# A change to a kernel

A Trainium2 kernel in raw Bass. Each change is traced through the code before it is run; then its result is given, and at the end why.

## The inputs

From the reference program:

~~~python
D_MODEL = 1024
BATCH = 1
SEQ = 512
DEPTH = 2
DEC_BATCH = 8
DEC_SEQ = 8
PAST_LEN = 256
PAGE_SIZE = 128
N_MIXERS = 2
N_A_LAYERS = (DEPTH + 1) // 2
N_B_LAYERS = DEPTH // 2
A_HEADS = 8
A_KDIM = 128
A_VDIM = 256
A_QK_WIDTH = A_HEADS * A_KDIM
A_V_WIDTH = A_HEADS * A_VDIM
A_CHUNK = 32
B_GROUPS = ((128, 1), (512, 4), (2048, 16))
B_HEADS_PER_GROUP = 4
B_HEAD_DIM = 128
B_N_HEADS = len(B_GROUPS) * B_HEADS_PER_GROUP
B_WIDTH = B_N_HEADS * B_HEAD_DIM
B_QBLOCK = 128
ROPE_THETA = 10000.0
EPS = 1e-6
kernel_name = 'hgrn2_dilated_swa_adaln_decode_step'
_drawn_inputs = setup_inputs
def setup_inputs(seed: int = 0) -> dict:
    key = jax.random.key(seed)
    ks = jax.random.split(key, 24)
    nrm = jax.random.normal
    f32 = jnp.float32
    Hg, hd = B_HEADS_PER_GROUP, B_HEAD_DIM
    return {
        'x_prompt': nrm(ks[0], (BATCH, SEQ, D_MODEL), f32),
        'x_sample': nrm(ks[1], (DEC_BATCH, DEC_SEQ, D_MODEL), f32),
        'state_hgrn': 0.5 * nrm(ks[2], (N_A_LAYERS, DEC_BATCH, A_HEADS, A_KDIM, A_VDIM), f32),
        'cache_kv_w128': nrm(ks[3], (N_B_LAYERS, DEC_BATCH, min(128, PAST_LEN), 2, Hg, hd), f32),
        'cache_kv_w512': nrm(ks[4], (N_B_LAYERS, DEC_BATCH, min(512, PAST_LEN), 2, Hg, hd), f32),
        'cache_kv_w2048': nrm(ks[5], (N_B_LAYERS, DEC_BATCH, min(2048, PAST_LEN), 2, Hg, hd), f32),
        'c_prompt': nrm(ks[6], (BATCH, D_MODEL), f32),
        'c_sample': nrm(ks[7], (DEC_BATCH, D_MODEL), f32),
        'norm_w': 1.0 + 0.01 * nrm(ks[8], (DEPTH, D_MODEL), f32),
        'ada_w': 0.5 * D_MODEL ** -0.5 * nrm(ks[9], (DEPTH, D_MODEL, 3 * D_MODEL), f32),
        'ada_b': 0.01 * nrm(ks[10], (DEPTH, 3 * D_MODEL), f32),
        'a_lower_bounds': 0.1 * nrm(ks[11], (DEPTH, A_QK_WIDTH), f32),
        'a_w_in': D_MODEL ** -0.5 * nrm(ks[12], (N_A_LAYERS, D_MODEL, 2 * A_QK_WIDTH + 2 * A_V_WIDTH), f32),
        'a_b_f': 0.1 * nrm(ks[13], (N_A_LAYERS, A_QK_WIDTH), f32),
        'a_g_norm_w': 1.0 + 0.01 * nrm(ks[14], (N_A_LAYERS, A_VDIM), f32),
        'a_w_out': A_V_WIDTH ** -0.5 * nrm(ks[15], (N_A_LAYERS, A_V_WIDTH, D_MODEL), f32),
        'b_w_in': D_MODEL ** -0.5 * nrm(ks[16], (N_B_LAYERS, D_MODEL, 4 * B_WIDTH), f32),
        'b_q_norm_w': 1.0 + 0.01 * nrm(ks[17], (N_B_LAYERS, B_HEAD_DIM), f32),
        'b_k_norm_w': 1.0 + 0.01 * nrm(ks[18], (N_B_LAYERS, B_HEAD_DIM), f32),
        'b_w_out': B_WIDTH ** -0.5 * nrm(ks[19], (N_B_LAYERS, B_WIDTH, D_MODEL), f32),
    }
def setup_inputs(seed=0):
    import zlib
    import numpy as np
    out = dict(_drawn_inputs(seed))
    spreads = {}
    factors = {'cache_kv_w128': 5.913,
     'cache_kv_w512': 8.0,
     'cache_kv_w2048': 8.0,
     'norm_w': 5.781,
     'a_g_norm_w': 8.0,
     'b_q_norm_w': 8.0,
     'b_k_norm_w': 8.0,
     'a_b_f': 3.167}
    for name, (base, spread) in spreads.items():
        noise = np.random.default_rng([zlib.crc32(name.encode()), seed]).standard_normal(out[name].shape)
        drawn = base * np.exp(spread * noise) if base else spread * noise
        out[name] = __import__('jax').numpy.asarray(drawn.astype(out[name].dtype))
    for name, factor in factors.items():
        out[name] = (out[name] * factor).astype(out[name].dtype)
    return out
~~~

## The kernel

This version passes the check below. Parts that the changes do not touch are left out, as marked.

~~~python
from contextlib import ExitStack
import numpy as np
import concourse.bass as bass
from concourse import mybir
F32 = mybir.dt.float32
F32R = mybir.dt.float32r
U8 = mybir.dt.uint8
ALU = mybir.AluOpType
ACT = mybir.ActivationFunctionType
AX_X = mybir.AxisListType.X
P = 128
D = 1024
KD = D // P
TP = 512
DB, DS = 8, 8
TS = DB * DS
T = TP + TS
HT = T // 2
HP = TP // 2
HS = HP + TS
# ... lines 21 to 29 left out
BH, BHD = 12, 128
# ... lines 31 to 40 left out
def perm(ap):
    return ap.rearrange("p (i q r) -> p r q i", q=4, r=4)
def quarters(ap):
    return ap.rearrange("p (r q i) -> p r q i", r=4, q=4)
def constants():
# ... lines 46 to 60 left out
    half = BHD // 2
    inv = (np.float32(THETA) ** (-np.arange(half, dtype=np.float32) / np.float32(half))).astype(np.float32)
# ... lines 63 to 76 left out
    for g, (window, dil) in enumerate(WINDOWS):
# ... lines 78 to 97 left out
def program(nc, I, O):
    with ExitStack() as ctx:
        def sb(name, shape, dt=F32, stack=ctx):
            return stack.enter_context(nc.sbuf_tensor(name, shape, dt))
        def sem(name):
            return ctx.enter_context(nc.semaphore(name))
# ... lines 104 to 113 left out
        ident = sb("ident", [P, P])
# ... lines 115 to 128 left out
        PJ = ctx.enter_context(nc.psum_tensor("PJ", [P, 4, 512], F32))
        X = ctx.enter_context(nc.psum_tensor("X", [P, 4, 512], F32))
        ada_banks = (X[:, 3, :], PJ[:, 3, :])
        ada_t0 = X[:, 3, 0:16 * NC_].rearrange("p (m n) -> p m n", n=NC_)
        WARM = 12
        FIRST_ADA = ((0, X[:, 2, :]), (2, PJ[:, 3, :]), (1, X[:, 2, :]), (3, X[:, 0, :]))
# ... lines 135 to 173 left out
        prow_done, os_turned = sem("prow_done"), sem("os_turned")
# ... lines 175 to 186 left out
        zeros_done = sem("zeros_done")
# ... lines 188 to 190 left out
        def cols(w, k0, nk, c0, width):
            return w[k0 * P:(k0 + nk) * P, c0:c0 + width].rearrange("(k p) c -> p k c", p=P)
        def piece(key, w, k0, nk, c0, width, freed):
            stream.append((key, cols(w, k0, nk, c0, width), nk, width, freed))
        aw, ow, adaw = I["a_w_in"][0], I["a_w_out"][0], I["ada_w"]
        count = {"split": 0, "used": 0}
        def split_piece(key, w, k0, nk, c0, width, ticket):
            count["split"] += 1
            split_no[key] = (count["split"] - 1, ticket)
            piece(key, w, k0, nk, c0, width, (raw_split, count["split"]))
        def used_piece(key, w, k0, nk, c0, width):
            count["used"] += 1
            piece(key, w, k0, nk, c0, width, (raw_used, count["used"]))
# ... lines 204 to 255 left out
        index = {x[0]: n for n, x in enumerate(stream)}
# ... lines 257 to 262 left out
        def raw_of(key):
            n = index[key]
            nk, width = stream[n][2:4]
            return raw[:, n % RAWS, 0:nk * width].rearrange("p (k c) -> p k c", k=nk)
        def parts_of(key):
            i = split_no[key][0] % SPLITS
            nk, width = stream[index[key]][2:4]
            return [w[:, i, 0:nk * width].rearrange("p (k c) -> p k c", k=nk) for w in (w_hi, w_lo)]
# ... lines 271 to 296 left out
        def pj(t, n=HT):
            return PJ[:, 2 * (t % 2):2 * (t % 2) + 2, 0:n]
        def halves(ap):
            return ap.rearrange("p (e n) -> p e n", e=2)
        def project_T(t, key, ks=range(KD), cut=HT):
# ... lines 302 to 304 left out
            for k in ks:
                for i, (a, b) in enumerate(((wh, h_hi), (wh, h_lo), (wl, h_hi))):
                    for e in range(2):
                        n0, n1 = (0, cut) if e == 0 else (cut, T)
                        last = nc.tensor.matmul(PJ[:, 2 * s + e, 0:n1 - n0], a[:, k, :], b[:, k, n0:n1],
# ... lines 310 to 312 left out
        def row_passes(tile, k, wh, wl):
            rows = slice(tile * P, tile * P + P)
# ... lines 315 to 317 left out
        def project_rows(t, keys, tiles, out_of, between=None):
            begin(t)
            for tile in tiles:
                for k in range(KD):
# ... lines 322 to 324 left out
                    for i, (a, b) in enumerate(passes):
# ... lines 326 to 333 left out
        def add_halves(n, src, low, out):
# ... lines 335 to 338 left out
            nc.vector.tensor_tensor(out, *parts, ALU.add).then_inc(pj_read[1], 1)
        def project_ada(n, bank):
# ... lines 341 to 343 left out
            for k in range(KD):
                q = k % 4 * 32
                last = nc.tensor.matmul(PJ[q:q + 32, bank, n % 4 * P:n % 4 * P + P], scT[:, k, :], w[:, k, :],
# ... lines 347 to 365 left out
        def turn_ada_groups(c):
            nc.tensor.wait_ge(adr_done, c + 1)
            nc.tensor.wait_ge(ada_done, c)
            for q in range(4):
                last = nc.tensor.transpose(ada_banks[c // 11][:, q * P:(q + 1) * P], adr[:, q * P:(q + 1) * P], ident[:])
            last.then_inc(adt_done, 1)
        def read_ada(layer, m0, m1, src):
            nc.vector.tensor_tensor(ada[:, layer, m0:m1, :], src,
                                    adab[:, layer, m0:m1].unsqueeze(2).to_broadcast([P, m1 - m0, NC_]),
                                    ALU.add).then_inc(ada_done, 1)
        def read_ada_chunk(chain, c):
            nc.vector.wait_ge(adt_done, c + 1)
            groups = ada_banks[c // 11].rearrange("p (m q n) -> p m n q", q=4, n=32)
            chain(nc.vector.tensor_reduce(out=adsum[:], in_=groups[:, :, 0:NC_, :], axis=AX_X, op=ALU.add))
            read_ada(c // 6, c % 6 * 4, c % 6 * 4 + 4, adsum[:])
        def make_amp(layer, k0, k1):
            nc.vector.scalar_tensor_tensor(out=amp[:, k0:k1], in0=ada[:, layer, KD + k0:KD + k1, :], scalar=1.0,
                                           in1=normw[:, layer, k0:k1].unsqueeze(2).to_broadcast([P, k1 - k0, NC_]),
                                           op0=ALU.add, op1=ALU.mult).then_inc(amp_done, 1)
        def norm_pe(sq, k):
            pe = nc.tensor
            pe.wait_ge(n_sq, KD + k + 1)
            for e in range(2):
                last = pe.matmul(X[:, e, 0:HT], ones[:], sq[:, k % 2, e * HT:(e + 1) * HT],
# ... lines 390 to 393 left out
        def norm_square(xT, sq, k):
# ... lines 395 to 397 left out
            act.activation(sq[:, k % 2, :], xT[:, k, :], ACT.Square).then_inc(n_sq, 1)
        def second_norm_act(act, chain):
            act.wait_ge(n_ms, 5 + KD)
            chain(act.activation(halves(rn1[:]), X[:, 0:2, 0:HT], ACT.Ln, bias=eps[:, 0:1], scale=1.0 / D))
            act.activation(quarters(rnp[:, 0:TP]), perm(rn1[:, 0:TP]), ACT.Exp, scale=-0.5)
# ... lines 403 to 411 left out
        def amplify(m):
# ... lines 413 to 415 left out
            dve.tensor_scalar(quarters(xa[:, m, 0:TP]), perm(xT1[:, m, 0:TP]), amp[:, m, 0:1], None, ALU.mult)
            dve.tensor_tensor(seqs(xa[:, m, TP:T]), seqs(xT1[:, m, TP:T]),
                              amp[:, m, 1:].unsqueeze(2).to_broadcast([P, DB, DS]), ALU.mult).then_inc(n_xs, 1)
        def second_norm_dve(dve):
            def scale_x(k):
                dve.tensor_tensor(xa[:, k, :], xa[:, k, :], rnp[:], ALU.mult).then_inc(n_xr, 1)
            def low(k):
                dve.wait_ge(n_hx, KD + k + 1)
                dve.scalar_tensor_tensor(out=h_lo[:, k, 0:TP], in0=xa[:, k, 0:TP], scalar=ada[:, 1, k, 0:1],
                                         in1=h_hi[:, k, 0:TP].bitcast(F32), op0=ALU.add, op1=ALU.subtract).then_inc(n_lo, 1)
# ... lines 426 to 436 left out
            dve.tensor_tensor(xs, xs, ada[:, 1, 0:KD, 1:].unsqueeze(3).to_broadcast([P, KD, DB, DS]),
                              ALU.add).then_inc(n_hs, 1)
# ... lines 439 to 444 left out
        def x_turned(k):
            return PJ[:, 2 * (k % 2), :], PJ[:, 2 * (k % 2) + 1, 0:TS]
        def first_norm_pe(n):
# ... lines 448 to 453 left out
            for e in range(2):
                last = pe.matmul(X[:, e, 0:HT], ones[:], nsq[:, slot, e * HT:(e + 1) * HT], start=(n == 0), stop=(n == 4))
            last.then_inc(n_ms, 1)
        def first_pe(pe):
            pe.wait_ge(s_x[0], 32)
            for k in range(KD):
# ... lines 460 to 464 left out
                for t in range(CH):
                    pe.transpose(rows[:, t * P:(t + 1) * P], x_row[:, t, k * P:(k + 1) * P], ident[:])
                pe.transpose(seqs, x_row[0:TS, CH, k * P:(k + 1) * P], ident[0:TS, 0:TS]).then_inc(x_t, 1)
                if k == 3:
                    pe.wait_ge(par_in, 16 * len(PARAMS))
                    pe.transpose(X[:, 2, 0:NPAR], par_rows, ident[0:NPAR, 0:NPAR]).then_inc(par_t, 1)
# ... lines 471 to 496 left out
        def first_tickets(pe, k):
            pe.wait_ge(n_hx, k + 1)
            pe.wait_ge(n_lo, k + 1)
            for t in range(2):
                pe.wait_ge(raw_split, t + 1)
                wh, wl = parts_of(("w", 0, t))
                for i, (a, b) in enumerate(((wh, h_hi), (wh, h_lo), (wl, h_hi))):
                    for e in range(2):
                        last = pe.matmul(PJ[:, 2 * t + e, 0:HT], a[:, k, :], b[:, k, e * HT:(e + 1) * HT],
# ... lines 506 to 508 left out
        def first_act(act, chain):
            act.wait_ge(ones_done, 2)
            logs_and_exps()
            for k in range(KD):
# ... lines 513 to 515 left out
                act.activation(nsq[:, k % 4, :], xT[:, k, :], ACT.Square).then_inc(n_sq, 1)
# ... lines 517 to 519 left out
            chain(act.activation(halves(rn[:]), X[:, 0:2, 0:HT], ACT.Ln, bias=eps[:, 0:1], scale=1.0 / D))
# ... lines 521 to 534 left out
        def first_dve(dve, chain):
            def scale_x(k):
                dve.tensor_tensor(oz[:, k, 0:TP], xT[:, k, 0:TP], rn[:, 0:TP], ALU.mult).then_inc(n_xr, 1)
# ... lines 538 to 541 left out
            def amplitudes(half):
                k0, k1 = 4 * half, 4 * half + 4
                dve.wait_ge(adt_done, 2 * half + 2)
                read_ada(0, k0, k1, ada_t0[:, k0:k1])
                read_ada(0, KD + k0, KD + k1, ada_t0[:, KD + k0:KD + k1])
                dve.wait_ge(ada_done, 2 * half + 2)
                make_amp(0, k0, k1)
                dve.wait_ge(amp_done, half + 1)
# ... lines 550 to 552 left out
                dve.tensor_tensor(xs, xs, by(ada[:, 0, k0:k1, 1:]), ALU.add).then_inc(n_hs, 1)
            for k in range(KD):
                dve.wait_ge(x_t, k + 1)
                rows, seqs = x_turned(k)
                dve.tensor_copy(xT[:, k, 0:TP], rows)
                dve.tensor_copy(xT[:, k, TP:T], seqs).then_inc(x_sb, 1)
# ... lines 559 to 572 left out
            chain(dve.tensor_tensor(oz[:, 0:KD, TP:T], xT[:, :, TP:T],
# ... lines 574 to 583 left out
            chain(dve.tensor_tensor(lbr[:, 0], lb[:, 0], lb[:, 1], ALU.add))
            chain(dve.reciprocal(lbr[:, 1], lbr[:, 0]))
            chain(dve.tensor_tensor(lb[:, 0], lb[:, 0], lbr[:, 1], ALU.mult))
            chain(dve.tensor_scalar(lb[:, 1], lb[:, 0], -1.0, 1.0, ALU.mult, ALU.add))
# ... lines 588 to 598 left out
        xT = sb("xT0", [P, KD, T], stack=pro)
# ... lines 600 to 622 left out
        at = sb("at", [P, CH, P], stack=st)
# ... lines 624 to 669 left out
        def act_step(act, chain, h):
# ... lines 671 to 677 left out
            def z_sigmoid(h, j):
                act.wait_ge(pj_ready, ticket_w(h, 4 + j) + 1)
                act.activation(halves(oz[:, 2 * h + j, :]), pj(j), ACT.Sigmoid).then_inc(z_sig, 1)
# ... lines 681 to 685 left out
            if new:
# ... lines 687 to 692 left out
                act.activation(halves(q_[:, b]), pj(0), ACT.Sigmoid).then_inc(q_sig, 1)
# ... lines 694 to 710 left out
            if new:
# ... lines 712 to 714 left out
                act.activation(halves(fg[:]), pj(1), ACT.Sigmoid, bias=bf[:, h:h + 1]).then_inc(pj_read[1], 1)
# ... lines 716 to 723 left out
                act.activation(v_[:, b, 0:CH, :].rearrange("p c v -> p (c v)"),
                               PJ[:, 0:2, :].rearrange("p e n -> p (e n)"), ACT.Copy).then_inc(pj_read[0], 1)
# ... lines 726 to 736 left out
            if new:
# ... lines 738 to 740 left out
                low_half(h, PJ[:, 2, 0:ADV], v_low[:])
                act.wait_ge(raw_used, 4 + 4 * h)
                act.activation(adr[:], PJ[:, 3, :], ACT.Copy).then_inc(adr_done, 1)
# ... lines 744 to 757 left out
        def dve_gram(dve, chain, g, i):
# ... lines 759 to 761 left out
            for n in range(4 if i == 3 else 0):
                src = X[0:TS, 2, n * TS:(n + 1) * TS]
                if n == 0:
                    chain(dve.tensor_tensor(ats[:], src, ident[0:TS, 0:TS], ALU.mult))
# ... lines 766 to 768 left out
            if i == 0:
                ins = dve.tensor_tensor(at[:], src, ident[:].unsqueeze(1).to_broadcast([P, CH, P]), ALU.mult)
# ... lines 771 to 793 left out
        def dve_step(dve, chain, h):
# ... lines 795 to 802 left out
            def z_gate(h, j):
                dve.wait_ge(z_sig, 2 * h + j + 1)
                dve.tensor_tensor(halves(oz[:, 2 * h + j, :]), pj(j), halves(oz[:, 2 * h + j, :]),
                                  ALU.mult).then_inc(pj_read[j], 1)
            if new:
                dve.wait_ge(q_sig, h + 1)
                dve.tensor_tensor(halves(q_[:, b]), pj(0), halves(q_[:, b]), ALU.mult).then_inc(pj_read[0], 1)
# ... lines 810 to 829 left out
            if new:
                ahead(4)
                wait_read(dve, ticket_w(h, 1))
                chain(dve.tensor_scalar(fg[:], fg[:], lb[:, 1, h:h + 1], lb[:, 0, h:h + 1], ALU.mult, ALU.add))
                if h >= 2:
                    dve.wait_ge(lv_done, XS * (h - 1))
                dve.tensor_scalar(k_[:, b], fg[:], -1.0, 1.0, ALU.mult, ALU.add).then_inc(k_done, 1)
# ... lines 837 to 848 left out
            if new:
                dve.wait_ge(g_done, h + 1)
                dve.tensor_tensor_scan(b_[:], reset[:], fg[:], 0.0, ALU.mult, ALU.add).then_inc(b_done, 1)
# ... lines 852 to 872 left out
            if scan:
                dve.wait_ge(up_ready, g + 1)
                if g >= 1:
                    dve.wait_ge(sp_out, 16 * g)
                chain(dve.tensor_copy(sc[:, 0], X[:, 0, 0:ADV]))
                for c in range(1, CH):
                    ins = dve.scalar_tensor_tensor(out=sc[:, c], in0=sc[:, c - 1], scalar=dl[:, gb, c:c + 1],
                                                   in1=X[:, c // 2, c % 2 * ADV:(c % 2 + 1) * ADV],
                                                   op0=ALU.mult, op1=ALU.add)
                    if c < CH - 1:
                        chain(ins)
                ins.then_inc(up_read, 1)
            if new:
                dve_level(dve, h, 7)
                add_halves(h, PJ[:, 2, 0:ADV], v_low[:], v_[0:TS, b, CH, :])
                ahead(5, 6)
                z_gate(h, 0)
                ahead(7)
            def new_states(b0, ready, bank, read):
                dve.wait_ge(ready, g + 1)
                for i in range(4):
                    n = b0 + i % 2 + i // 2 * 4
                    ins = dve.scalar_tensor_tensor(out=s0[:, gb, n], in0=s0[:, gb, n],
                                                   scalar=dl[:, gb, CH + n:CH + n + 1],
                                                   in1=X[:, bank + i // 2, i % 2 * ADV:(i % 2 + 1) * ADV],
                                                   op0=ALU.mult, op1=ALU.add)
                ins.then_inc(read, 1)
            if scan:
                new_states(0, ua_ready, 2, ua_read)
            if new and h < AH - 1:
                z_gate(h, 1)
                ahead(8)
            if scan:
                new_states(2, ub_ready, 0, ub_read)
        def dve_residual(dve, chain, layer, t, m, xT, yg):
# ... lines 908 to 918 stand in the diff
            chain(dve.tensor_tensor(seqs(yg[:, s]), seqs(ys),
                                    ada[:, layer, 2 * KD + m, 1:].unsqueeze(2).to_broadcast([P, DB, DS]), ALU.mult))
            dve.tensor_tensor(xT[:, m, TP:T], xT[:, m, TP:T], yg[:, s], ALU.add).then_inc(pj_read[s], 1)
        def level_blocks(i):
            if i < 6:
                return ((0, P, 0, P),)
            L = LEVELS[i - 1]
            return tuple((x, x + L, x + L, x + 2 * L) for x in range(0, P, 2 * L))
        def pe_grams(pe, g, levels):
            b = g % 2
            for i in levels:
                pe.wait_ge(lv_done, XS * g + i)
                if i == 0:
                    pe.wait_ge(k_done, g + 1)
                    wait_read(pe, ticket_w(g, 0))
                    if g >= 1:
                        pe.wait_ge(ms_read, g)
                if i == 3 and g >= 1:
                    pe.wait_ge(fin_done, 2 * g)
                if i >= 2:
                    pe.wait_ge(gram_read, 8 * g + i - 1)
                pair = lambda n: (k_[:, b], q_[:, b]) if n == 0 else (qk[:, n - 1], qk[:, n - 1])
                left, right = pair(i)
                for n in range(4 if i == 3 else 0):
                    pe.matmul(X[0:TS, 2, n * TS:(n + 1) * TS], pair(n)[0][:, TP:T], pair(n)[1][:, TP:T],
                              start=True, stop=True)
                for c in range(CH):
                    for s0_, s1_, t0_, t1_ in level_blocks(i):
                        last = pe.matmul(X[s0_:s1_, i % 2, c * P + t0_:c * P + t1_], left[:, c * P + s0_:c * P + s1_],
                                         right[:, c * P + t0_:c * P + t1_], start=True, stop=True)
                last.then_inc(gram_ready, 1)
        def pe_states(pe, g):
            b = g % 2
            pe.wait_ge(gram_read, 8 * g + 8)
            pe.wait_ge(lv_done, XS * g + XS)
            for c in range(CH):
                pe.transpose(X[:, 3, c * P:(c + 1) * P], kh[:, c * P:(c + 1) * P], ident[:])
            pe.transpose(X[0:TS, 1, 0:P], kh[:, TP:T], ident[:]).then_inc(kt_ready, 1)
# ... lines 957 to 979 left out
        def pe_new_states(pe, g, b0, bank, ready):
            for i in range(2):
                for x in range(2):
                    r = slice(32 * x, 32 * x + 32)
# ... lines 984 to 997 left out
        def pe_step(pe, h):
# ... lines 999 to 1018 left out
            if new:
# ... lines 1020 to 1028 left out
                project_rows(ticket_w(h, 2), keys, range(CH),
                             lambda c: PJ[:, c // 2, c % 2 * ADV:(c % 2 + 1) * ADV], between)
# ... lines 1031 to 1039 left out
            if new:
                project_rows(ticket_w(h, 3), keys, [CH], lambda c: PJ[:, 2, 0:ADV])
                project_ada(19 + 4 * h, 3)
                project_T(ticket_w(h, 4), ("w", h, 4))
            if scan:
                pe.wait_ge(os_done, g + 1)
                pe_new_states(pe, g, 0, 2, ua_ready)
            if new:
                pe.wait_ge(adr_done, 5 + h)
                if h < AH - 1:
                    project_T(ticket_w(h, 5), ("w", h, 5))
            elif scan:
                out0_units(2)
            if scan:
                pe.wait_ge(up_read, g + 1)
                pe_new_states(pe, g, 2, 0, ub_ready)
                pe.wait_ge(ua_read, g + 1)
                for j in range(2):
                    for c in range(CH):
                        out = X[:, 2 + j, c * P:(c + 1) * P]
                        last = pe.matmul(out, v_[:, g % 2, c, j * P:(j + 1) * P], at[:, c], start=True, stop=(c == 0))
                        if c:
                            last = pe.matmul(out, sc[:, c - 1, j * P:(j + 1) * P], qe[:, g % 2, c * P:(c + 1) * P],
                                             start=False, stop=True)
                last.then_inc(op_ready, 1)
        def pe_out(pe, name, m, blocks):
            layer, nk = (0, 8) if name == "out0" else (1, 6)
            t = (OUT0, OUT1)[layer] + m
            for n in blocks:
                if n % nk == 0:
                    pe.wait_ge(raw_split, split_no[(name, m, n // nk)][0] + 1)
                if n == 0:
                    begin(t)
                if m == 0:
                    pe.wait_ge(ol_done, 2 * AH * layer + n + 1)
                wh, wl = parts_of((name, m, n // nk))
# ... lines 1076 to 1083 stand in the diff
        def o_hi(n):
            return h_flat[n // 8][:, n % 8 * T:(n % 8 + 1) * T]
        def oz_hi(n0, n1):
            act = nc.scalar
            act.wait_ge(pj_ready, OUT0)
            for n in range(n0, n1):
                act.wait_ge(fin_done, n + 1)
                act.activation(o_hi(n), oz[:, n, :], ACT.Copy).then_inc(oh_done, 1)
        def oz_lo(n0, n1):
            for n in range(n0, n1):
                nc.vector.wait_ge(oh_done, n + 1)
                nc.vector.tensor_tensor(oz_low[:, n, :], oz[:, n, :], o_hi(n).bitcast(F32),
                                        ALU.subtract).then_inc(ol_done, 1)
        def split_out(split, name, m):
            for key in ((name, m, 1), (name, m + 1, 0)):
                if m and key[1] < KD:
                    split(key)
        out0_done = [0]
        def out0_units(upto):
            pe_out(nc.tensor, "out0", 0, range(out0_done[0], upto))
            out0_done[0] = max(out0_done[0], upto)
        st2 = ExitStack()
        tail = oz[:].rearrange("p a b -> p (a b)")[:, BH * T:]
        tail_at = [0]
        def in_tail(*shape):
            n = int(np.prod(shape))
            ap = tail[:, tail_at[0]:tail_at[0] + n]
            tail_at[0] += n
            assert tail_at[0] <= (2 * AH - BH) * T
            names = "abcd"[:len(shape)]
            return ap.rearrange(f"p ({' '.join(names)}) -> p {' '.join(names)}", **dict(zip(names, shape))) \
                if len(shape) > 1 else ap
        tcos = sb("tcos", [P, CH + 1, 2, BHD], stack=st2)
        tsin = sb("tsin", [P, CH + 1, 2, BHD], stack=st2)
        ra = sb("ra", [P, 2 * 2 * BHD], stack=st2)
        sq_ = sb("sq_", [P, 2 * 2 * BHD], mybir.dt.bfloat16, stack=st2)
        rb = sb("rb", [P, 2 * 2 * BHD], stack=st2)
        rows = sb("rows", [P, 2, CH + 1, 2, BHD], stack=st2)
        qkT = sb("qkT", [P, 3, 2, T], stack=st2)
        vr = sb("vr", [P, 3, CH + 1, BHD], stack=st2)
        p0_all = sb("p0", [P, CH * TP], stack=st2)
        p0 = p0_all[:, 0:2 * TP].rearrange("p (t k) -> p t k", t=CH)
        swaps = p0_all[:, 3 * TP:3 * TP + 2 * P + 8]
        p12 = sb("p12", [P, 2, CH, P], stack=st2)
        pt = sb("pt", [P, CH, TP], stack=st2)
        kvc = sb("kvc", [P, KVS, DB, BHD], stack=st2)
        kcT = sb("kcT", [P, DB, P], stack=st2)
        pz = sb("pz", [P, 4, DB, 32], stack=st2)
        m12 = sb("m12", [P, 2, P], U8, stack=st2)
        MS = 4 * P + 3 * TS
        ps_ = in_tail(MS)
        ms_ = in_tail(MS // 4).bitcast(U8)[0:TS]
        pts = in_tail(3, TS)
        qs = in_tail(DB, 32)
        prow = in_tail(3, P)
        m0 = in_tail(2 * P // 4).bitcast(U8)
        stats = in_tail(2, 3, CH)
        nm, sm = stats[:, 0], stats[:, 1]
        nat = in_tail(2, CH)
        to_rows, to_nat = swaps[:, 0:P], swaps[:, P:2 * P]
        of_r, of_t = swaps[:, 2 * P:2 * P + 4], swaps[:, 2 * P + 4:2 * P + 8]
        swap_z, swap_t, cx0 = in_tail(8 * CH), in_tail(8 * CH), in_tail(CH)
        wx, cx = (in_tail(3, CH) for _ in range(2))
        mn, den = in_tail(CH), in_tail(CH)
        nms, sms, wxs, cxs = (in_tail(3) for _ in range(4))
# ... lines 1149 to 1154 stand in the diff
        cs_raw = pt_flat[:, 1024:1024 + 2 * (CH + 1) * 64].rearrange("p (s t c) -> p s t c", s=2, t=CH + 1)
        qkw = pt_flat[:, 512:512 + 2 * BHD].rearrange("p (s c) -> p s c", s=2)
        vt0 = pt_flat[:, 0:T]
        pt0 = pt_flat[:, 2 * TP:4 * TP].rearrange("p (s k) -> p s k", s=CH)
        masks_raw = p0_all
        n0, n12 = 2 * P, 2 * P
        masks = ((m0, masks_raw[:, 0:n0], I["c_mask0"]),
                 (m12[:].rearrange("p g k -> p (g k)"), masks_raw[:, n0:n0 + n12], I["c_mask12"]),
                 (ms_, masks_raw[0:TS, n0 + n12:n0 + n12 + MS], I["c_masks"]))
        xpark1 = nc.dram_tensor("xpark1", (P, KD * T), F32, kind="Internal").ap()
        st3 = ExitStack()
        xT2 = sb("xT2", [P, KD, T], stack=st3)
        yg2 = sb("yg2", [P, 2, TS], stack=st3)
        yr = sb("yr", [P, 2, CH + 1, P], stack=st3)
        st3.close()
        SCALE = BHD ** -0.5
        CACHES = ("cache_kv_w128", "cache_kv_w512", "cache_kv_w512", "cache_kv_w2048")
        TILE_AT = (0, TP - 320, TP - 192, TP)
        SEG = (0, 192, 512, MS)
        GROUP_OF = (0, 1, 1, 2)
        kv_total, kv_count = [], [0] * KVS
        def kv_tile(j, i):
            return (8 * j + i) % KVS
        def kv_load(sp, j, i):
            m, n, side = 8 * j + i, i % 4, i // 4
            if m == 0:
                sp.wait_ge(n_hx, 2 * KD + 1)
                sp.wait_ge(n_lo, 2 * KD + 1)
            if m >= KVS:
                jj, ii = divmod(m - KVS, 8)
                sp.wait_ge(*((kc_t, 4 * jj + ii + 1) if ii < 4 else (vc_used, jj + 1)))
            slot = m % KVS
            src = I[CACHES[n]][0, :, :, side, j, :].rearrange("b k c -> k b c")
            if n == 3:
                parts = [(kvc[16 * x:16 * x + 16, slot], src[x:PAST:16]) for x in range(DS)]
# ... lines 1190 to 1217 left out
        after = {}
# ... lines 1219 to 1234 left out
        def chunk_in(j, g, c):
# ... lines 1236 to 1238 left out
            elif j == 0 and g == 0:
                out = PJ[:, 2 * c:2 * c + 2, 0:256]
            else:
                out = PJ[:, bank, :].rearrange("p (t f) -> p t f", t=2)
            return out.rearrange("p t (s c) -> p t s c", s=2)
        def seq_rows(j, g):
            return X[:, 2, 0:256] if j == 0 and g == 0 else PJ[:, 2, 0:256]
# ... lines 1246 to 1293 left out
        def rope_pool(pool, j, g, c):
# ... lines 1295 to 1308 left out
            nc.gpsimd.tensor_tensor(out, out, ra[0:p, 0:n * 256], ALU.add).then_inc(rows_done, 1)
        def rows_k(pe, j, t, tile, kk, first):
            key = ("a", j, t + kk)
            pe.wait_ge(raw_split, split_no[key][0] + 1)
            for k in range(4):
                passes = row_passes(tile, 4 * kk + k, *parts_of(key))
                for i, (a, b) in enumerate(passes):
                    last = pe.matmul(PJ[:, tile // 2, tile % 2 * 256:tile % 2 * 256 + 256], a, b[:, k, :],
                                     start=(first and k == 0 and i == 0),
# ... lines 1318 to 1328 left out
        def pe_first_rows(pe):
# ... lines 1330 to 1332 left out
            def product(out, tile, k):
                passes = row_passes(tile, k, *parts[k // 4])
                for i, (a, b) in enumerate(passes):
# ... lines 1336 to 1338 left out
            for k in range(KD):
# ... lines 1340 to 1343 left out
                for tile in range(CH):
                    last = product(PJ[:, tile, 0:256], tile, k)
# ... lines 1346 to 1365 left out
        def pe_v0_rows(pe, j):
            wait_read(pe, ticket_a(j, 8))
            pe.wait_ge(s_mask, 3 * j + 1)
            for t in range(CH):
                pe.transpose(X[:, 0, t * P:(t + 1) * P], vt0[:, t * P:(t + 1) * P], ident[:])
            pe.transpose(X[0:TS, 1, 0:P], vt0[:, TP:T], ident[:]).then_inc(v0_t, 1)
        def pe_qkt(pe, j, g):
# ... lines 1373 to 1382 left out
            for s in range(2):
                for t in range(CH):
                    pe.transpose(X[:, s, t * P:(t + 1) * P], rows[:, w % 2, t, s, :], ident[:])
                last = pe.transpose(X[:, 2, s * TS:(s + 1) * TS], rows[0:TS, w % 2, CH, s, :], ident[0:TS, 0:TS])
# ... lines 1387 to 1404 left out
        def pe_kt(pe, j, n):
# ... lines 1406 to 1412 left out
            for b in range(DB):
                last = pe.transpose(X[:, b // 4, b % 4 * P:(b % 4 + 1) * P], kvc[:, kv_tile(j, n), b, :], ident[:])
            last.then_inc(kc_t, 1)
        def s_rows(g):
            return (PJ[0:TS, 3, 0:192], X[0:TS, 3, 0:320], X[0:TS, 2, 0:192])[g]
# ... lines 1418 to 1420 left out
        def pe_st(pe, j, n):
# ... lines 1422 to 1429 left out
            out = (PJ[:, 3], X[:, 3], X[:, 3], X[:, 2])[n]
# ... lines 1431 to 1449 left out
        def pe_pt0(pe, a):
            pe.wait_ge(p_scaled, 2 * a + 2)
            pe.wait_ge(kc_read, 4 * a + 4)
            for s in range(CH):
                for n in range(2 if s < CH - 1 else 1):
                    last = pe.transpose(X[:, s // 2, (s % 2 * 2 + n) * P:(s % 2 * 2 + n + 1) * P],
                                        p0[:, s + n, (1 - n) * P:(2 - n) * P], ident[:])
            last.then_inc(pt_ready, 1)
        def pe_pt12(pe, a, j):
# ... lines 1459 to 1462 left out
            for g in range(2):
                for r in range(CH):
                    last = pe.transpose(X[:, g, r * P:(r + 1) * P], p12[:, g, r, :], ident[:])
            last.then_inc(pt_ready, 1)
        def pe_pts(pe, a, j):
# ... lines 1468 to 1470 left out
            for n in range(4):
                pe.transpose(X[:, 2, n * TS:(n + 1) * TS], ps_[0:TS, TILE_AT[n]:TILE_AT[n] + P], ident[0:TS, 0:TS])
            for g in range(3):
                c0 = SEG[g + 1] - TS
                last = pe.transpose(X[0:TS, 2, (4 + g) * TS:(5 + g) * TS], ps_[0:TS, c0:c0 + TS], ident[0:TS, 0:TS])
            last.then_inc(pts_ready, 1)
        def pe_m(pe, a, g):
            if g == 0:
                pe.wait_ge(pt_read, 2 * a + 1)
                pe.wait_ge(ss_mask, 3 * a + 3)
                for t in range(CH):
                    for s in range(max(t - 1, 0), t + 1):
                        last = pe.matmul(X[:, 3, t * P:(t + 1) * P], vr[:, 0, s, :], pt0[:, s, (t - s) * P:(t - s + 1) * P],
                                         start=(s == max(t - 1, 0)), stop=(s == t))
            else:
                pe.wait_ge(pt_read, 2 * a + 2)
                pe.wait_ge(o_read, 3 * a + g)
                for r in range(CH):
                    last = pe.matmul(X[:, 3, r * P:(r + 1) * P], vr[:, g, r, :], pt[:, g - 1, r * P:(r + 1) * P],
                                     start=True, stop=True)
            last.then_inc(o_ready, 1)
        def pe_ms(pe, a, j):
            pe.wait_ge(pts_read, a + 1)
            if j < GH:
                pe.wait_ge(qkt_read, 3 * j + 3)
            for i in range(4, 8):
                pe.wait_ge(kv_in[kv_tile(a, i)], kv_value(a, i))
            for tiles in ((0, 3), (1, 2)):
                for half, n in enumerate(tiles):
                    if n != 2:
                        g, r = GROUP_OF[n], slice(TS * half, TS * half + TS)
                        pe.matmul(X[r, 2, g * P:(g + 1) * P], pts[0:TS, g, :], vr[0:TS, g, CH, :], start=True, stop=False)
                for i in range(4):
                    for half, n in enumerate(tiles):
                        g = GROUP_OF[n]
                        for x in range(2):
                            r0 = TS * half + 32 * x
                            last = pe.matmul(X[r0:r0 + 32, 2, g * P:(g + 1) * P], own(pz[:, n], 4 * x + i),
                                             kvc[:, kv_tile(a, 4 + n), 4 * x + i, :], start=(n == 2 and i == 0), stop=(i == 3))
# ... lines 1510 to 1518 stand in the diff
            for k in range(12 if j < GH - 1 else 8):
                if k == 9:
                    pe.wait_ge(ss_mask, 3 * j + 1)
                if j == 0 and k < 2:
                    if k == 0:
                        pe_first_rows(pe)
                elif k < 8 and k % 2 == 0:
                    pe_rows_01(pe, j, k)
                elif k < 8:
                    pe_rows_23s(pe, j, k - 1)
                else:
                    project_T(ticket_a(j, k), ("a", j, k), cut=HP if k == 8 else HT)
                if old:
                    if k == 0:
                        pe_st(pe, a, 3)
                        pe_swap(pe, 2 * a + 1, 0)
                    if k == 2:
                        pe_pt0(pe, a)
                    if k == 4:
                        pe_m(pe, a, 0)
                        pe_pt12(pe, a, j)
                        pe_pts(pe, a, j)
                    if k == 6:
                        pe_m(pe, a, 1)
                if k in (3, 5, 7):
                    pe_qkt(pe, j, (3, 5, 7).index(k))
                if old and k == 7:
                    pe_m(pe, a, 2)
                    pe_ms(pe, a, j)
                if k == 7:
                    pe_kt(pe, j, 0)
                if old and k == 7:
                    pe_turn(pe, a)
                if k == 8:
# ... lines 1553 to 1565 left out
        def pe_last(pe):
            j = GH - 1
            tickets = {k: (ticket_a(j, k), ("a", j, k)) for k in range(8, 12)}
            project_T(*tickets[8], cut=HP)
# ... lines 1570 to 1600 left out
        def act_attention(act, chain, j):
            a, old = j - 1, j > 0
            def qkt(g):
# ... lines 1604 to 1607 left out
                if g == 0:
                    for s in range(2):
                        act.activation(perm(qkT[:, 0, s, 0:TP]), quarters(X[:, s, :]), ACT.Copy)
# ... lines 1611 to 1614 left out
            def rows_out(a):
                act.wait_ge(vc_used, a + 1)
                act.activation(prow.rearrange("p g c -> p (g c)"), X[:, 2, 0:3 * P], ACT.Copy).then_inc(prow_done, 1)
# ... lines 1618 to 1644 left out
            def z_sigmoid(k):
                act.wait_ge(pj_ready, ticket_a(j, k) + 1)
                act.activation(halves(oz[:, (k - 9) * GH + j, :]), pj(k), ACT.Sigmoid).then_inc(za_sig, 1)
            def vt0_out():
# ... lines 1649 to 1651 left out
                for e in range(2):
                    act.activation(perm(vt0[:, 0:TP])[:, 2 * e:2 * e + 2],
                                   PJ[:, e, 0:HP].rearrange("p (r q i) -> p r q i", r=2, q=4), ACT.Copy)
                act.activation(vt0[:, TP:T], PJ[:, 1, HP:HS], ACT.Copy).then_inc(pj_read[0], 1)
# ... lines 1656 to 1665 left out
            def pts_out(a):
                act.wait_ge(pts_ready, a + 1)
                act.wait_ge(zeros_done, 2)
# ... lines 1669 to 1677 left out
            for k in range(12 if j < GH - 1 else 8):
# ... lines 1679 to 1682 left out
                elif 7 <= k <= 8:
                    if k == 7:
# ... lines 1685 to 1689 left out
                        for g in range(2):
                            ins = act.activation(vr[:, 1 + g, 0:CH, :], PJ[:, 0:2, :].rearrange(
# ... lines 1692 to 1695 left out
                        low_half(AH + 4 * j + 3, PJ[:, 2, 0:256], seq_sum)
# ... lines 1697 to 1764 left out
        def dve_attention(dve, chain, j):
            a, old = j - 1, j > 0
            def mask(g):
# ... lines 1768 to 1771 left out
                if g == 0:
                    for t0, t1, c0 in ((0, 1, P), (1, CH, 0)):
                        ins = dve.scalar_tensor_tensor(
                            out=p0[:, t0:t1, c0:], in0=m0[:, c0:].unsqueeze(1).to_broadcast([P, t1 - t0, 2 * P - c0]),
                            scalar=NEG, in1=X[:, t0:t1, c0:2 * P], op0=ALU.mult, op1=ALU.add)
                    parts = ((nat[:, 0, 0:1], p0[:, 0:1, P:]), (nat[:, 0, 1:CH], p0[:, 1:CH, :]))
                else:
                    x = p12[:, g - 1]
                    parts = ((nm[:, g], x),)
                    ins = dve.scalar_tensor_tensor(
                        out=x, in0=m12[:, g - 1, :].unsqueeze(1).to_broadcast([P, CH, P]), scalar=NEG,
                        in1=X[:, 1 + g, :].rearrange("p (r k) -> p r k", k=P), op0=ALU.mult, op1=ALU.add)
# ... lines 1784 to 1790 left out
            def mask_s(jj, g):
# ... lines 1792 to 1797 left out
                dve.scalar_tensor_tensor(out=x, in0=ms_[:, c0:c1], scalar=NEG, in1=s_rows(g),
                                         op0=ALU.mult, op1=ALU.add).then_inc(ss_mask, 1)
# ... lines 1800 to 1807 left out
            def factors(n, w, s, c, d):
                chain(dve.tensor_tensor(c, w, s, ALU.mult))
                chain(dve.tensor_tensor(d, c[:, 0], c[:, 1], ALU.add))
                chain(dve.tensor_tensor(d, d, c[:, 2], ALU.add))
                chain(dve.reciprocal(d, d))
                chain(dve.tensor_tensor(c, w, d.unsqueeze(1).to_broadcast([n, 3, d.shape[1]]), ALU.mult))
            def gate_o(a, g):
                dve.wait_ge(o_ready, 3 * a + g + 1)
                z, o = oz[:, g * GH + a, 0:TP], X[:, 3, :]
                if g == 0:
                    z, o = quarters(z), perm(o)
                dve.tensor_tensor(z, z, o, ALU.mult).then_inc(o_read, 1)
            def z_gate(k):
                dve.wait_ge(za_sig, 3 * j + k - 8)
                z = halves(oz[:, (k - 9) * GH + j, :])
# ... lines 1823 to 1840 left out
            def stats_out():
# ... lines 1842 to 1847 left out
                chain(dve.tensor_reduce(out=stats[:, :, 0, :].rearrange("p s r -> p r s"),
                                        in_=swap_t.rearrange("p (r s t) -> p r s t", r=4, s=2), axis=AX_X, op=ALU.add))
            def scale_p0(a):
# ... lines 1851 to 1856 left out
                chain(dve.tensor_reduce(out=cx0, in_=picked, axis=AX_X, op=ALU.add))
# ... lines 1858 to 1883 left out
            for k in range(12 if j < GH - 1 else 8):
# ... lines 1885 to 1890 left out
                elif k == 7:
                    add_halves(AH + 4 * j + 3, PJ[:, 2, 0:256], seq_sum, vr[0:TS, 1:3, CH, :])
# ... lines 1893 to 1974 left out
        def pe_y(pe, m):
# ... lines 1976 to 1979 left out
            for t in range(CH):
                pe.transpose(X[:, bank, t * P:(t + 1) * P], xT2[:, m, t * P:(t + 1) * P], ident[:])
            pe.transpose(X[0:TS, bank + 1, 0:P], xT2[:, m, TP:T], ident[:]).then_inc(y_t, 1)
# ... lines 1983 to 1989 left out
        def store_y(act, m):
            act.wait_ge(y_read, m + 1)
            f = slice(m * P, (m + 1) * P)
# ... lines 1993 to 1998 left out
        def _(sp):
            x_tiles = I["x_prompt"][0].rearrange("(t p) f -> p t f", p=P)
            sp.dma_start(ident[:], I["c_ident"]).then_inc(s_ident, 16)
# ... lines 2002 to 2010 left out
            for n, (key, src, nk, width, freed) in enumerate(stream):
# ... lines 2012 to 2018 left out
                if loads_of(src) == 2:
                    for x in range(2):
                        half = (dst[:, :, x * P:(x + 1) * P], src[:, :, x, :]) if width > P else (
                            dst[:, 3 * x:3 * x + 3, :], src[:, x])
                        sp.dma_start(*half).then_inc(raw_in[n % RAWS], 16)
                else:
                    sp.dma_start(dst, src).then_inc(raw_in[n % RAWS], 16)
                if key == ("w", 0, 2):
                    sp.wait_ge(x_sb, KD)
                    sp.dma_start(xpark, xT[:].rearrange("p k t -> p (k t)")).then_inc(parked, 16)
# ... lines 2029 to 2049 left out
                    wait_read(sp, OUT0 + 7)
                    sp.dma_start(xpark1, xT1[:].rearrange("p k t -> p (k t)")).then_inc(parked1, 16)
                for what, args in after.get(n, ()):
                    what(sp, *args)
                if key == ("out1", 1, 1):
                    sp.wait_ge(os1_read, GH)
                    sp.wait_ge(k_out[0], 80 * 6)
                    sp.wait_ge(k_out[1], 80 * 6)
                    sp.wait_ge(v_out, 192 * GH)
                    sp.dma_start(xT2[:].rearrange("p k t -> p (k t)"), xpark1).then_inc(unparked1, 16)
            for x in range(2):
                sp.wait_ge(y_out[x], 32 * (KD // 2))
        @block.gpsimd
        def _(pool):
            nc.gpsimd.memset(ones[:], 1.0).then_inc(ones_done, 1)
            nc.gpsimd.memset(eps[:], EPS).then_inc(ones_done, 1)
            nc.gpsimd.memset(scT[:], 0.0).then_inc(ones_done, 1)
            for n in range(3):
                s = n % 2 * 2
                pool.wait_ge(n_sq, 2 * n + 2)
                nc.gpsimd.tensor_tensor(nsq[:, s], nsq[:, s], nsq[:, s + 1], ALU.add).then_inc(sq_sum, 1)
            pool.wait_ge(n_ms, 5)
            nc.gpsimd.memset(qz[:], 0.0).then_inc(ones_done, 1)
            pool.wait_ge(ones_done, 4)
            pool.wait_ge(parked, 16)
            nc.gpsimd.tensor_tensor(twice[:], ident[:, 0:TS], ident[:, TS:P], ALU.add).then_inc(ones_done, 1)
            for h in range(AH + 1):
                if h < AH:
                    pool_scan(pool, h)
                if 1 <= h <= AH - 2:
                    pool.wait_ge(sq_done, h)
                    nc.gpsimd.tensor_tensor(sq0[:, 0], sq0[:, 0], sq0[:, 1], ALU.add).then_inc(sum_done, 1)
            pool.wait_ge(n_lo, 2 * KD + 1)
            pool.wait_ge(n_hx, 2 * KD + 1)
# ... lines 2084 to 2089 stand in the diff
                for g in range(3):
                    for c in range(3):
                        rope_pool(pool, j, g, c)
                for g in range(3):
                    pool.wait_ge(qkt_read, 3 * j + g + 1)
                    if j or g:
                        pool.wait_ge(st_ready, 4 * j + (0, 1, 3)[g])
                    nc.gpsimd.tensor_copy(qs[:, :, 0:DS], qkT[:, g, 0, TP:T].rearrange("p (b t) -> p b t", b=DB)).then_inc(qs_done, 1)
        @block.scalar
        def _(act):
            chain = Count(act, act_ch)
            act.dma_start(c_row[0:1, :], I["c_prompt"]).then_inc(s_c, 16)
            act.dma_start(c_row[1:NC_, :], I["c_sample"]).then_inc(s_c, 16)
            act.wait_ge(s_c, 32)
            act.activation(c_sg[:], c_row[:], ACT.Sigmoid).then_inc(c_sig, 1)
            row = 0
            for name, n in PARAMS:
                act.dma_start(par_rows[row:row + n, :], I[name].rearrange("l (m p) -> (l m) p", p=P)).then_inc(par_in, 16)
                row += n
            act.dma_start(fold[:], I["c_fold"]).then_inc(s_fold, 16)
            first_act(act, chain)
            split_hi(("w", 0, 2))
            for h in range(AH + 2):
                act_step(act, chain, h)
            logs_and_exps()
            for m in range(KD):
                split_out(split_hi, "out0", m)
                if m == KD - 1:
                    split_hi(("a", 0, 0))
                wait_read(act, OUT0 + m)
                norm_square(xT1, nsq1, m)
            second_norm_act(act, chain)
            act.wait_ge(parked1, 16)
            for j in range(GH):
# ... lines 2124 to 2168 left out
        def _(pe):
# ... lines 2170 to 2174 left out
            for k in range(KD):
                last = pe.transpose(X[:, 3, k * NC_:(k + 1) * NC_], c_sg[:, k * P:(k + 1) * P], ident[0:NC_, 0:NC_])
# ... lines 2177 to 2208 left out
    arrays, I, O = {}, {}, {}
# ... lines 2210 to 2213 left out
        I[name] = nc.dram_tensor(f"in_{name}_dram", a.shape, mybir.dt.from_np(a.dtype), kind="ExternalInput").ap()
# ... lines 2215 to 2219 left out
~~~

## The check

Each version is built for the chip and then run in the instruction-level simulator with its race detector on. The run must end, and the outputs must be finite and agree with the reference within bounds. A version can fail by a data race, a semaphore race, a deadlock, NaN or inf, wrong values, a read of memory that it has not written, or a refusal by the build. The simulator fills memory that was never written with NaN and refuses most reads of bytes that still belong to an earlier tile. The race detector takes semaphore waits and drains, with what follows from them, as order. Queue order serves between TensorE's matmuls and transposes, except in the row-tile case below; on another engine it does not order a compute instruction's write after an earlier compute instruction's read, whatever the distance. It also counts as data races, when nothing orders them, two engines on one PSUM bank and 32-partition quadrant, reads included; two matmuls from different row tiles of one tiling mode into one bank and quadrant; and two Pool instructions in which different Q7 cores both read or both write the same 16 partitions, the cores being counted from each operand's start partition. A wait on an engine's compute instruction covers its earlier compute instructions. Most reads of SBUF or PSUM bytes last written under another tensor's name are refused, padding included.

## Change 1, to the kernel above

~~~diff
--- before.py
+++ after.py
@@ -908,11 +908,14 @@
             s = t % 2
             dve.wait_ge(pj_ready, t + 1)
             gate = ada[:, layer, 2 * KD + m, 0:1]
-            y, ys, x = PJ[:, 2 * s:2 * s + 2, 0:HP], PJ[:, 2 * s + 1, HP:HS], xT[:, m, 0:TP]
-            pairs = [(y, halves(x))]
+            y, y1, x = PJ[:, 2 * s, 0:HT], PJ[:, 2 * s + 1, 0:TP - HT], xT[:, m, 0:TP]
+            ys = PJ[:, 2 * s + 1, TP - HT:HT]
+            pairs = [(y, x[:, 0:HT]), (y1, x[:, HT:TP])]
             if layer:
-                y = y.rearrange("p e (r q i) -> p e r q i", r=2, q=4)
-                pairs = [(y[:, r // 2, r % 2], perm(x)[:, r]) for r in range(4)]
+                row = lambda ap: ap.rearrange("p (q i) -> p q i", i=32)
+                pairs = [(row(y[:, 0:P]), perm(x)[:, 0]), (row(y[:, P:2 * P]), perm(x)[:, 1]),
+                         (row(y[:, 2 * P:HT]), perm(x)[:, 2, 0:1]), (row(y1[:, 0:P - 32]), perm(x)[:, 2, 1:4]),
+                         (row(y1[:, P - 32:TP - HT]), perm(x)[:, 3])]
             for y, x in pairs:
                 dve.scalar_tensor_tensor(out=x, in0=y, scalar=gate, in1=x, op0=ALU.mult, op1=ALU.add)
             seqs = lambda ap: ap.rearrange("p (b t) -> p b t", b=DB)
@@ -1076,8 +1079,8 @@
                 blk = n if layer == 0 else n % 3 * GH + n // 3
                 lo = oz_low[:, blk, :]
                 for i, (a, b) in enumerate(((wh, o_hi(n)), (wh, lo), (wl, o_hi(n)))):
-                    for e, (x, z) in enumerate(((0, HP), (HP, T))):
-                        last = pe.matmul(PJ[:, 2 * (t % 2) + e, 0:z - x], a[:, n % nk, :], b[:, x:z],
+                    for e in range(2):
+                        last = pe.matmul(PJ[:, 2 * (t % 2) + e, 0:HT], a[:, n % nk, :], b[:, e * HT:(e + 1) * HT],
                                          start=(n == 0 and i == 0), stop=(n == 2 * nk - 1 and i == 2))
             if blocks and blocks[-1] == 2 * nk - 1:
                 last.then_inc(pj_ready, 1)
@@ -1149,6 +1152,7 @@
         mns, dens = in_tail(1), in_tail(1)
         ssum, rr = in_tail(2, 4), in_tail(2, 4)
         seq_sum = in_tail(2 * P)[0:TS]
+        both = in_tail(TS)
         st2.close()
         xa = kvc[:].rearrange("p s b c -> p (s b c)")[:, 0:KD * T].rearrange("p (k t) -> p k t", k=KD)
         pt_flat = pt[:].rearrange("p r k -> p (r k)")
@@ -1510,9 +1514,11 @@
             last.then_inc(vc_used, 1)
         def pe_turn(pe, a):
             pe.wait_ge(prow_done, a + 1)
-            for g, first, half in ((0, True, 0), (1, True, 0), (1, False, 1), (2, True, 1)):
-                last = pe.matmul(X[:, 2, g * TS:(g + 1) * TS], prow[:, g, :], ident[:, TS * half:TS * half + TS],
-                                 start=first, stop=(g != 1 or not first))
+            for g, half in ((0, 0), (2, 1)):
+                rows_of = slice(TS * half, TS * half + TS)
+                pe.transpose(X[:, 2, g * TS:(g + 1) * TS], prow[rows_of, g, :], ident[rows_of, rows_of])
+            pe.wait_ge(zeros_done, 3)
+            last = pe.matmul(X[:, 2, TS:2 * TS], prow[:, 1, :], both, start=True, stop=True)
             last.then_inc(os_turned, 1)
         def pe_attention(pe, j):
             a, old = j - 1, j > 0
@@ -2084,6 +2090,7 @@
             pool.wait_ge(parked1, 16)
             nc.gpsimd.memset(qs, 0.0).then_inc(zeros_done, 1)
             nc.gpsimd.memset(pz[:], 0.0).then_inc(zeros_done, 1)
+            nc.gpsimd.tensor_tensor(both, ident[:, 0:TS], ident[:, TS:P], ALU.add).then_inc(zeros_done, 1)
             pool.wait_ge(zeros_done, 1)
             pool.wait_ge(tab_done, 1)
             for j in range(GH):
~~~

### Trace

1. The hunks, in order.
- `dve_residual`: the read of `PJ` banks `2*s`, `2*s+1` moves from a split at `HP` to a split at `HT`; `ys` moves to columns `TP-HT:HT`; layer 1 gets five pairs in place of four.
- `pe_out`: each matmul writes `0:HT` of bank `2*(t%2)+e` from `b[:, e*HT:(e+1)*HT]`.
- New name `both = in_tail(TS)`, inside the tail of `oz`.
- `pe_turn`: four matmuls become two transposes and one matmul into `X[:, 2]`, with a new wait `zeros_done >= 3`.
- Pool queue: a `tensor_tensor` writes `both` and adds a third increment of `zeros_done`.

2. Constants. `TP=512`, `TS=64`, `T=576`, `HT=288`, `HP=256`, `HS=320`, `TP-HT=224`.

3. `pe_out`. For `e=0`, tokens 0:288 go to bank `2*(t%2)`, columns 0:288. For `e=1`, tokens 288:576 go to the next bank, columns 0:288. Does an output fit a bank? 288 fp32 is under 512. The flags are unchanged: `start` at `n == 0 and i == 0` fires once per bank, since each `e` has its own bank. First trip n=0, middle n=8, last `n = 2*nk-1` (15 or 11) all write the same columns. `last.then_inc(pj_ready, 1)` still sits on the final matmul.

4. `dve_residual`, layer 0. `y` holds tokens 0:288 and pairs with `x[:, 0:HT]`. `y1 = PJ[:, 2*s+1, 0:224]` holds tokens 288:512 and pairs with `x[:, HT:TP]`, 224 wide. `ys` is columns 224:288 of that bank, tokens 512:576, 64 wide, which `seqs` splits 8 by 8. Every column read was written in step 3, and `dve.wait_ge(pj_ready, t + 1)` orders the reads.

5. Layer 1. `perm(x)` has shape [p, r=4, q=4, i=32]. In the old code column c of the product stood for r = c//128, q = c%128//32, i = c%32; only the bank cut moves.
- `y[:, 0:128]` is r=0 and `y[:, 128:256]` is r=1, each [4,32].
- `y[:, 256:288]` is r=2, q=0, shape [1,32], against `perm(x)[:, 2, 0:1]`.
- `y1[:, 0:96]` is c=288:384, r=2, q=1..3, shape [3,32], against `perm(x)[:, 2, 1:4]`.
- `y1[:, 96:224]` is c=384:512, r=3, shape [4,32].

Do the five in-place updates overlap? Element index is 16i+4q+r, and the (r,q) sets are disjoint and cover all sixteen. Each instruction has one PSUM tensor input, `in0`. The release `then_inc(pj_read[s], 1)` is on a later VectorE instruction and covers them.

6. Room for `both`. Tail size is `(2*AH-BH)*T`; with `AH=8` heads that is 4*576 = 2304. `MS = 512+192 = 704`, `CH=4`. Sum: 704, 176 (880), `pts` 192 (1072), `qs` 256 (1328), `prow` 384 (1712), `m0` 64 (1776), `stats` 24 (1800), `nat` 8 (1808), 32+32+4 (1876), 24 (1900), 8 (1908), 12 (1920), 2 (1922), 16 (1938), `seq_sum` 256 (2194), `both` 64 (2258). 2258 <= 2304, so the assert holds. The offset is a whole fp32 element, under the name `oz`.

7. Writer of `both`. The Pool instruction reads `ident[:, 0:TS]` and `ident[:, TS:P]` in SBUF and writes 128 partitions, so each core keeps to its own 16. It stands behind `pool.wait_ge(n_lo, 2*KD+1)`, `n_hx` and `parked1`, which come after layer 0's residual and so after the last use of `oz` blocks 12 to 15. Its neighbours write `pz` and `qs`, other bytes. It is written once, and `pe.wait_ge(zeros_done, 3)` comes before the only read; 3 is the total of all increments. The product `prow[:, 1, :].T @ both` gives rows 0:64 plus rows 64:128, the sum the two removed g=1 matmuls built.

8. Older waits on `zeros_done`. `pool.wait_ge(zeros_done, 1)` now follows three increments, and `act.wait_ge(zeros_done, 2)` sits below the new total. Can another increment meet them? All three come from the Pool queue. The check's text says a wait on an engine's compute instruction covers its earlier compute instructions, so value 2 maps to the `pz` memset. The Trainium skill, "GPSIMD Engine Reference", warns that cores run ahead into the next instruction, yet each core takes its instructions in turn and completion needs all eight, so instruction 3 cannot finish before instruction 2. No cycle arises: the new instruction waits on nothing from `pe_turn`.

9. `pe_turn`, run for a=0 (and alike for every later a). After `prow_done >= 1`:
- g=0: transpose of `prow[0:64, 0, :]` with `ident[0:64, 0:64]` into `X[:, 2, 0:64]`.
- g=2: transpose of `prow[64:128, 2, :]` with `ident[64:128, 64:128]` into `X[:, 2, 128:192]`.
- g=1: matmul with 128 contraction rows into `X[:, 2, 64:128]`.

Values: input [64,128] turns to [128,64]; the old form selected rows 0:64 for g=0 and rows 64:128 for g=2, which are the same rows. `start=True` on the last matmul clears bits and leaves data, and nothing accumulates afterwards. Both operands of each transpose start on one partition, so the operands are consistent.

10. Tile positions of those transposes. The Trainium skill, "TensorE: Matmul & The Clock Gate", states that a transpose is a matmul, that the row position follows the operands' start partition in SBUF, and that matmuls in distinct row groups run concurrently. The first contracts over partitions 0:64, row tile 0. The second contracts over 64:128, row tile 64. Both are 64 rows by 128 output partitions, one tiling mode. Both write bank `X[:, 2]` on all four quadrants. The old code contracted over all 128 partitions each time, a single row tile.

11. Does anything order the two? They are issued back to back in the `for g, half` loop; the first carries no `then_inc`, and no wait or drain lies between. `pe.wait_ge(zeros_done, 3)` comes after both and concerns Pool only. The check withholds queue order between row tiles of one tiling mode in one bank and quadrant. Do disjoint columns 0:64 and 128:192 help? The Trainium skill, "PSUM — Partial Sum Buffer", says different row tiles may not access one bank at once and that a different address in the same bank and quadrant still collides.

12. Does the passing code contradict this? `pe_ms` uses `pts[0:TS]` and `vr[0:TS]` for both halves, with outputs on different partitions: same row tile, different quadrants. `pe_qkt` writes bank 2 twice from `rows[0:TS]`, again one row tile. The outputs of `pe_new_states` are in lines left out. No printed line shows two row tiles in one bank and quadrant, so step 11 stands as an unordered pair.

13. Weighing. Steps 3 to 7 close on shapes, space and values. Step 8 leaves a small chance of a semaphore complaint at `zeros_done`, which would come earlier, but one in-order source argues against it. The pair of transposes in step 11 is met on every schedule, at the first `pe_turn`, j=1, k=7. The forecast is a data race on bank `X[:, 2]` between two row tiles.

Verdict before the run: it fails with a data race (chance of passing: 6 in 100).

### Result

The version failed with a data race.

~~~text
PsumBankConflict: PSUM bank conflict (core 0): PE WRITE(X) and the earlier PE WRITE(X) both use PSUM bank 6, partitions 0-31, and nothing orders them: the earlier instruction is PE instruction #5620 and engine PE is only synchronized with PE instructions through #5611. PSUM collision: two Tensor Engine matmuls from different row tiles (stationary operands at SBUF partitions 0 and 64, tiling mode 64x128) write the same PSUM bank quadrant (partitions 0-127 and 0-127) without ordering. The PE array runs different row tiles of one tiling mode concurrently; on trn2 this is NRT error 1004 (PSUM_COLLISION) at 4 or more fp32 columns per matmul and silently wrong sums at 1-2 columns.
Prior Instruction I-11807 :  PE Matmult wait:S[prow_done]>=1 out=[dt.float32@X_set+1024:[[2048, 128], [1, 64]]] in=[dt.float32@ident_set:[[128, 64], [1, 64]], dt.float32@oz_set+8240:[[9216, 64], [1, 128]]] start_tensor_calc=True stop_tensor_calc=True is_transpose=True tile_size=(64, 128) tile_position=(0, 0) 
Current Instruction I-11808 :  PE Matmult out=[dt.float32@X_set+1152:[[2048, 128], [1, 64]]] in=[dt.float32@ident_set+8256:[[128, 64], [1, 64]], dt.float32@oz_set+598320:[[9216, 64], [1, 128]]] start_tensor_calc=True stop_tensor_calc=True is_transpose=True tile_size=(64, 128) tile_position=(64, 0) 
~~~

## Trying a fix

Step 11 found it: I-11807 at `tile_position=(0, 0)` and I-11808 at `(64, 0)`, both 64x128, write PSUM bank 6, `X[:, 2]`. A repair can order the first transpose's completion before the second; a semaphore wait inside `pe_turn` does so and keeps both transposes.

~~~diff
--- before.py
+++ after.py
@@ -173,4 +173,5 @@
         kc_t, kc_read, st_ready, qs_done = sem("kc_t"), sem("kc_read"), sem("st_ready"), sem("qs_done")
         prow_done, os_turned = sem("prow_done"), sem("os_turned")
+        half_turned = sem("half_turned")
         ss_ready, ss_mask, ss_max, ss_exp = sem("ss_ready"), sem("ss_mask"), sem("ss_max"), sem("ss_exp")
         cs_in, ws_exp, ps_scaled = sem("cs_in"), sem("ws_exp"), sem("ps_scaled")
@@ -1517,5 +1518,7 @@
             for g, half in ((0, 0), (2, 1)):
                 rows_of = slice(TS * half, TS * half + TS)
-                pe.transpose(X[:, 2, g * TS:(g + 1) * TS], prow[rows_of, g, :], ident[rows_of, rows_of])
+                pe.transpose(X[:, 2, g * TS:(g + 1) * TS], prow[rows_of, g, :],
+                             ident[rows_of, rows_of]).then_inc(half_turned, 1)
+                pe.wait_ge(half_turned, 2 * a + half + 1)
             pe.wait_ge(zeros_done, 3)
             last = pe.matmul(X[:, 2, TS:2 * TS], prow[:, 1, :], both, start=True, stop=True)
~~~

Each transpose now raises `half_turned`, and TensorE waits for `2*a+1` and then `2*a+2`, so the row tiles never overlap and the `both` matmul follows both. Each later increment is issued after the wait for the earlier count, and nothing circular arises. Remaining risks are one more semaphore against the budget, the older `zeros_done` waits, and a second row-tile conflict with a later bank writer in left-out lines. These look small. Chance of passing: 85 in 100.

The patched version passed the check.

The pass confirms that ordering the two transposes is enough for the check; the patched version was not run on a chip. The patch cures the fault, and all of the change stays. It also adds more order than needed: the wait for `2 * a + 2` stands before a full-height matmul, where queue order serves. It takes one more semaphore. No printed line shows another place to mend.

## Why change 1 failed

The deciding rule stands in the check and in the Trainium skill, "PSUM — Partial Sum Buffer": different row tiles of one tiling mode may not write one bank and quadrant unordered, disjoint columns included. Before the change, all four matmuls contracted over 128 partitions, a single row tile, so queue order served. A chip would be harmed too (not run): the same page reports error 1004 at four or more fp32 columns per matmul.

The trace in hindsight. Steps 10 and 11 decided it, and they hold. The tail sum recounts to 2258 of 2304, and `prow` at 12*576 + 1328 = 8240 matches `oz_set+8240`. Step 6 took `AH=8` and `CH=4` from left-out lines; the row of 9216 = 16*576 confirms the first. Step 7's claim on `oz` blocks 12 to 15 rested on left-out lines, and step 12 left the outputs of `pe_new_states` open for the same reason; the patched version's run brought up no race in either place. Step 8's doubt is settled in the simulator: the patched version keeps all three increments of `zeros_done` and passes. Its run also compared the outputs with `both`, the two transposes and the `HT` split in place, which supports steps 3 to 5, 7 and 9.

To carry over. When a full-height matmul is replaced by transposes or matmuls on partition slices, read each operand's start partition as its row tile, and check whether two different row tiles of one tiling mode write one PSUM bank and quadrant with no wait or drain that orders them. Disjoint columns and TensorE queue order do not separate them.
